# A change to a kernel

A Trainium2 kernel in raw Bass. Each change is traced through the code before it is run; then its result is given, and at the end why.

## The inputs

From the reference program:

~~~python
D_MODEL = 1024
BATCH = 1
SEQ = 256
DEPTH = 2
CHUNK = 64
Q_BLOCK = 128
NORM_EPS = 1e-6
RWKV_HEADS = 8
RWKV_HEAD_DIM = 64
RWKV_WIDTH = RWKV_HEADS * RWKV_HEAD_DIM
DECAY_LORA = 64
ICLR_LORA = 64
GATE_LORA = 128
DECAY_SCALE = math.exp(-0.5)
LNX_EPS = 64e-5
MLA_HEADS = 8
Q_LORA = 384
KV_LORA = 256
QK_NOPE = 64
QK_ROPE = 32
V_HEAD = 64
ROPE_THETA = 10000.0
D_FF = 2816
N_EXPERTS = 8
TOP_K = 2
D_FF_EXPERT = 3584
N_DENSE = (DEPTH + 1) // 2
N_MOE = DEPTH // 2
SHIFT_SIZES = (RWKV_WIDTH, RWKV_WIDTH, RWKV_WIDTH, DECAY_LORA, ICLR_LORA, GATE_LORA)
REST_SIZES = (Q_LORA, KV_LORA, QK_ROPE, D_MODEL, D_MODEL)
SHIFT_WIDTH = sum(SHIFT_SIZES)
IN_WIDTH = SHIFT_WIDTH + sum(REST_SIZES)
HEAD_DIM = 64
A_HEADS = 8
IDX_HEADS = 4
IDX_DIM = 64
TOPK_MAX = 256
B_HEADS = 4
B_VDIM = 2 * HEAD_DIM
D_A = A_HEADS * HEAD_DIM
D_B = B_HEADS * B_VDIM
FFN_HIDDEN = -(-8 * D_MODEL // (3 * 256)) * 256
EPS = 1e-6
DENSE_Q_BLOCK = 128
SPARSE_Q_BLOCK = 32
POS_OFFSET_MAX = 4096
def setup_inputs(seed=0):
    out = dict(first_inputs(seed))
    for name, value in second_inputs(seed + 1).items():
        if name != "x":
            out[name + "_2"] = value
    return out
def setup_inputs(seed=0):
    import zlib
    import numpy as np
    out = dict(_drawn_inputs(seed))
    spreads = {}
    factors = {'a0': 3.275,
     'k_k': 4.222,
     'lnx_g': 3.534,
     'lnx_b': 4.752,
     'q_norm': 7.506,
     'kv_norm': 3.501,
     'router_b': 3.096,
     'a_q_norm_2': 8.0,
     'a_k_norm_2': 8.0,
     'idx_k_norm_2': 3.684,
     'b_q_norm_2': 4.416,
     'b_k_norm_2': 4.991,
     'b_subln_2': 3.488}
    for name, (base, spread) in spreads.items():
        noise = np.random.default_rng([zlib.crc32(name.encode()), seed]).standard_normal(out[name].shape)
        drawn = base * np.exp(spread * noise) if base else spread * noise
        out[name] = __import__('jax').numpy.asarray(drawn.astype(out[name].dtype))
    for name, factor in factors.items():
        out[name] = (out[name] * factor).astype(out[name].dtype)
    return out
~~~

## The kernel

This version passes the check below. Parts that the changes do not touch are left out, as marked.

~~~python
import math
from contextlib import ExitStack
import numpy as np
import concourse.bass as bass
import concourse.mybir as mybir
F32 = mybir.dt.float32
I32 = mybir.dt.int32
ALU = mybir.AluOpType
ACT = mybir.ActivationFunctionType
AX = mybir.AxisListType
P = 128
T = 256
TT = T // P
D = 1024
KD = D // P
# ... lines 16 to 36 left out
NJ = 6
# ... lines 38 to 162 left out
        self.before, self.per = list(self.done), per
# ... lines 164 to 167 left out
def build(nc, A, out):
    ctx = ExitStack()
    with ctx:
        def sb(name, shape, dt=F32):
            return ctx.enter_context(nc.sbuf_tensor(name, shape, dt))
        def sem(name):
            return ctx.enter_context(nc.semaphore(name))
# ... lines 175 to 178 left out
        ones = sb("ones", [P, P])
# ... lines 180 to 187 left out
        mod = sb("mod", [P, 24])
# ... lines 189 to 199 left out
        bank = [ctx.enter_context(nc.psum_tensor(f"bank{i}", [P, 512], F32)) for i in range(NB)]
        accum = ctx.enter_context(nc.psum_tensor("accum", [P, KD, T], F32))
        area = [b[:, :] for b in bank] + [accum[:, 2 * i:2 * i + 2, :].rearrange("p j t -> p (j t)") for i in range(4)]
# ... lines 203 to 206 left out
        dve_step, act_step = sem("dve_step"), sem("act_step")
        silu_ready = sem("silu_ready")
        acc_full = sem("acc_full")
# ... lines 210 to 249 left out
        x_squared, squares_added = sem("x_squared"), sem("squares_added")
        state_ready = sem("state_ready")
        tanh_w = sem("tanh_w")
        up_in = sem("up_in")
        vectors_in, vectors_first = sem("vectors_in"), sem("vectors_first")
        vectors_zeroed = sem("vectors_zeroed")
        x_in = sem("x_in")
        x_ready = sem("x_ready")
        yg_ready = sem("yg_ready")
        ysub = sem("ysub")
        sent, heard, used_banks = {}, {}, {}
        def one(name):
            sent[name] = sent.get(name, 0) + 1
            return 1
# ... lines 264 to 267 left out
            def next_of(name, per=1):
                k = heard[who, name] = heard.get((who, name), 0) + per
                return k
            def read_out(key):
                b, k, per = used_banks[key]
                return drained[b], count(k + 1, per)
            def full(key):
                b, k, per = used_banks[key]
                return filled[b], count(k + 1, per)
            def stepped():
                steps[0] += 1
                return steps[0]
            return reg, count, next_of, read_out, full, stepped
        def psum_of(key):
            return area[used_banks[key][0]]
        def reader_of(key):
            return drained[used_banks[key][0]]
# ... lines 285 to 291 left out
        def c(name, lo=0, hi=None):
            a, w = CONST[name]
            return con[:, a + lo:a + (w if hi is None else hi)]
# ... lines 295 to 300 left out
        def col1(l, name, j=0, n=1):
            i = V1[name] + j
            return pv[:, l, i:i + n]
# ... lines 304 to 331 left out
        sq = h
# ... lines 333 to 347 left out
        wide_at = y_at + NJ * D
# ... lines 349 to 352 left out
        pick_out = sh[:, 6:12, :]
# ... lines 354 to 357 left out
        hid_e = sg[:, 0:12, :].rearrange("p (j b) t -> p j (b t)", j=NJ)
        copies = [sg[:, 12:16, :].rearrange("p (b m) t -> p b (m t)", b=2), up]
        def hidT(j, lo, hi):
            return h[:, 2 * j:2 * j + 2, :].rearrange("p m t -> p (m t)")[:, lo:hi] if j < 4 else \
                qa[:, 2 * j - 8:2 * j - 6, :].rearrange("p m t -> p (m t)")[:, lo:hi]
# ... lines 363 to 369 left out
        def y_of(j):
            return W4[:, y_at + j * D:y_at + (j + 1) * D]
# ... lines 372 to 383 left out
        xg, sqg = tiles(18, 8), sg[:, 0:8, :]
        picked, placed, unpicked = words(16), words(16), words(16)
        keys, ranks, ids, key_of, left, most, more, need = (words(8) for _ in range(8))
        upto, before, base, nth_at, nth_rank = (words(8) for _ in range(5))
# ... lines 388 to 408 left out
        def _(pe):
# ... lines 410 to 412 left out
            def mm(o, lhsT, rhs, start=True, stop=True, last=False, skip=False):
                ins = nc.tensor.matmul(o, lhsT, rhs, start=start, stop=stop, skip_group_check=skip)
                if wide_release and not last:
                    ins.then_inc(wide_used[wide_release.pop(0)], 1)
                elif release and not last:
                    ins.then_inc(ring_used[release.pop(0)], 1)
                return ins
            def take(key):
                b, k, per = used_banks[key] = banks.next()
                if k or per:
                    pe.wait_ge(drained[b], count(k, per))
                return bank[b], filled[b]
# ... lines 425 to 446 left out
            def piece(kc, n=None):
# ... lines 448 to 450 left out
                return s, (lambda k0, lo, hi: ring[:, s, k0 * n + lo:k0 * n + hi])
# ... lines 452 to 455 left out
            def sumsq(tag, groups, src=sq, take=take):
                pe.wait_ge(squared, next_of("squared"))
                for g, js in enumerate(groups):
                    t, f = take(tag + (g,))
                    contract(t[:, 0:T], len(js), lambda k: ones[:, :], lambda k: src[:, js[k], :]).then_inc(f, 1)
# ... lines 461 to 465 left out
            def mod_piece(l, i, q):
                s, w = piece(8)
                for k in range(KD):
                    g = 32 * (k % 4)
                    ins = mm(accum[g:g + 32, mod_at[l, i], :], cpad[:, k, 11 - q:43 - q], w(k, 0, 256),
                             q == 0 and k < 4, q == 11 and k >= 4, last=q == 11 and k == KD - 1, skip=True)
# ... lines 472 to 474 left out
            def mod_columns(l, i, at=None):
                at = mod_at[l, i] + 1 if at is None else at
                pe.wait_ge(mod_copied, next_of("mod_copied"))
                for m in range(2):
                    ins = mm(accum[:, at, 12 * m:12 * m + 12], mod_rows[l, i][:, m * P:(m + 1) * P],
                             c("pick_q"), last=True, skip=True)
                ins.then_inc(mod_full, 1)
            def attention(tag, q_of, k_of, v_of, rows, take_scores, beside=None):
# ... lines 483 to 500 left out
                for hd in range(n):
# ... lines 502 to 514 left out
                    mm(o, v_of(hd, 0), pT[:, hd % 2, 0:T], True, False, last=True, skip=True)
                    mm(t[rows(hd), P:T], v_of(hd, 1), pT[:, hd % 2, T:T + P], False, True, last=True,
                       skip=True).then_inc(f, 1)
            def first_norm_sums(tag):
                place = []
                def pair(p):
# ... lines 521 to 523 left out
                    pe.wait_ge(x_squared, next_of("x_squared"))
                    for k in (2 * p, 2 * p + 1):
                        ins = mm(t[:, 0:T], ones[:, :], sq[:, k, :], k == 0, k == KD - 1, last=k == KD - 1)
                    if p == 3:
                        ins.then_inc(f, 1)
                return pair
            def zeroed_columns(key, take=take):
                t, f = take(key)
                mm(t[:, 0:TT], zeros, con[:, 0:TT], True, False, skip=True)
                return t, f
            def column_sums(t, k, src, by, final=False):
                for a in range(TT):
                    ins = mm(t[:, a:a + 1], src[:, k, a * P:(a + 1) * P], by, False, final, last=final, skip=True)
                return ins
# ... lines 538 to 543 left out
            def norm_sums(tag, take=take, single=False):
                def pair(p):
# ... lines 546 to 548 left out
                    one_ = ones[:, 0:1]
                    if single:
                        pe.wait_ge(squares_added, next_of("squares_added"))
                        column_sums(t, 0, sq, one_)
                        pe.wait_ge(x_squared, next_of("x_squared", 4))
                        column_sums(t, 6, sq, one_)
                        pe.wait_ge(x_squared, next_of("x_squared"))
                    else:
                        pe.wait_ge(squares_added, next_of("squares_added"))
                        column_sums(t, 0, sq, one_)
                        column_sums(t, 1, sq, one_)
                        pe.wait_ge(x_squared, next_of("x_squared", 3))
                        column_sums(t, 4, sq, one_)
# ... lines 562 to 567 stand in the diff
            def two_norm_sums():
                def pair(p):
# ... lines 570 to 584 stand in the diff
                return pair
            def normed_h(k):
                pe.wait_ge(h_ready, next_of("h_ready"))
# ... lines 588 to 597 left out
            def project(tag, kt, src, pair=None):
                n = 2048 // kt
                for q in range(D // n):
                    s, w = piece(kt)
                    for m in range(n // P):
# ... lines 603 to 605 left out
                        if pair and at in (2, 4, 6):
                            pair(at // 2 - 1)
                    release.append(s)
                if pair:
                    pair(3)
# ... lines 611 to 622 left out
            def ffn_down(key, b):
                s2, w2 = piece(2)
                for k in range(2):
                    pe.wait_ge(*read_out(key + (k,)))
                    for m in range(KD):
                        mm(accum[:, m, :], w2(k, m * P, m * P + P), hid[:, b, k, :], False, False,
                           last=(k == 1 and m == KD - 1), skip=True)
                release.append(s2)
            def ffn_last(key, b, pair):
                s2, w2 = piece(2)
                for k in range(2):
                    pe.wait_ge(*read_out(key + (k,)))
                for m in range(KD):
                    for k in range(2):
                        ins = mm(accum[:, m, :], w2(k, m * P, m * P + P), hid[:, b, k, :], False, k == 1,
                                 last=(k == 1 and m == KD - 1), skip=True)
                    if m % 2:
                        ins.then_inc(acc_full, one("acc_full"))
                    if pair and m > 4 and m % 2:
                        pair(m // 2 - 2)
                release.append(s2)
                for p in (2, 3) if pair else ():
                    pair(p)
            def fold_mods():
                t, f = take(("mods",))
                pe.wait_ge(mod_used[23 % 3], 8)
                for n in range(24):
                    w, q = divmod(n, 12)
                    g = 32 * (q % 4)
                    ins = mm(t[g:g + 32, w * T:(w + 1) * T], cpad[:, KD, 11 - q:43 - q], mod_part[:, n, :], q < 4, q >= 8,
                             last=True, skip=True)
                ins.then_inc(f, 1)
            def folded_columns():
                pe.wait_ge(*read_out(("mods",)))
                t, f = take(("mod_columns",))
                for w in range(2):
                    for m in range(2):
                        ins = mm(t[:, 24 * w + 12 * m:24 * w + 12 * m + 12], mods_rows[:, w * T + m * P:w * T + (m + 1) * P],
                                 c("pick_q"), last=True, skip=True)
                ins.then_inc(f, 1)
            def ffn(key, rows, pair):
                n, mods = FF // FW, key == ("ffn", 0)
                for i in range(n):
# ... lines 666 to 670 left out
                    for b in range(0 if i else 4):
                        mm(accum[:, 2 * b:2 * b + 2, :].rearrange("p m t -> p (m t)"), zeros, con[:, 0:512],
                           True, False, skip=True)
# ... lines 674 to 677 left out
                ffn_last(key + (n - 1,), (n - 1) % 2, pair)
# ... lines 679 to 684 left out
            def turn_picks(n):
                t, f = take_at(("picks", n), 4 + n % 2)
                for j in range(2):
                    for a in range(TT):
# ... lines 689 to 697 stand in the diff
                for a in range(TT):
                    for g in range(2):
# ... lines 700 to 711 left out
                mm(t[:, 0:4], ones[0:64, :], small[0:64, 0:4], last=True).then_inc(f, 1)
# ... lines 713 to 716 left out
                mm(t[:, 8:16], ones[:, :], router["sel"](0), False, True, last=True)
                mm(t[:, 16:24], ones[:, :], router["sel"](0), True, False, last=True)
                mm(t[:, 16:24], ones[:, :], router["sel"](1), False, True, last=True).then_inc(f, 1)
# ... lines 720 to 726 left out
                way = [pe.value_load(place_ids[0:1, EXPERTS + q:EXPERTS + q + 1], min_val=0, max_val=EXPERTS - 1)
                       for q in range(NJ)]
                pe.wait_ge(grouped, next_of("grouped"))
                def gather_dynamic(k):
                    t, f = take_at(("dynamic", k), 4 + k % 2)
                    contract(t[:, 0:NJ * STRIP].rearrange("p (j i) -> p j i", i=STRIP), TT,
                             lambda a: h_nat[:, a, k * P:(k + 1) * P], lambda a: first_slots(pick_in[:, a, :]))
                    contract(t[:, NJ * STRIP:NDYN * STRIP], TT,
                             lambda a: h_nat[:, a, k * P:(k + 1) * P], lambda a: pick_in[:, a, LATE:]).then_inc(f, 1)
                gather_dynamic(0)
                def weights(n, s):
# ... lines 738 to 741 left out
                    if q < NJ:
                        return w[:, bass.ds(way[q] * WAYS, WAYS)]
                    return copies[n % 2][:, q - SPARE, :]
                for n, (kind, i, k) in enumerate(PIECES):
# ... lines 746 to 752 left out
                    for j in range(NJ):
                        key = ("e" + kind, i, j) if kind != "d" else ("ed", i, k // 4, j)
                        if first:
                            if kind == "d" and k == 0:
                                if i == CHUNKS_E - 1:
                                    for m in range(j + 1 if j else 0, min(j + 2, NJ)):
# ... lines 759 to 762 left out
                        for c4 in range(4):
# ... lines 764 to 768 left out
                            ins = mm(o[r, 0:WAYS], tokens, weights(n, s), first, last, last=last and c4 == 3, skip=True)
# ... lines 770 to 781 left out
                for j in range(NJ):
                    pe.wait_ge(*read_out(("ed", CHUNKS_E - 1, 0, j)))
                for m in range(KD):
# ... lines 785 to 793 stand in the diff
            pe.wait_ge(ident_in, next_of("ident_in", 16))
            pe.wait_ge(c_in, next_of("c_in", 16))
            t, f = take(("c",))
# ... lines 797 to 823 left out
            for l in range(2):
                rest_at, mods_at, held = [0], [0], [None]
                def rest_tile():
# ... lines 827 to 832 left out
                    lo, M, at = tile
                    t, f = take_upper(("in", l, at))
                    contract(t[0:M, 0:T], KD, lambda k: w(k, lo, lo + M), lambda k: h[:, k, :]).then_inc(f, 1)
# ... lines 836 to 856 left out
                for _, n, ms in B1_PIECES:
                    s, w = piece(8, n)
                    for lo, M, at in ms:
                        t, f = take(("in", l, at))
                        contract(t[0:M, 0:T], KD, lambda k: w(k, lo, lo + M),
                                 lambda k: h[:, k, :] if i else normed_h(k)).then_inc(f, 1)
                        if lo:
# ... lines 864 to 947 left out
                for ch in range(NCH):
# ... lines 949 to 973 left out
                    for hd in range(HEADS):
# ... lines 975 to 977 left out
                        mm(o, Bn[rc, a, hc], U[rc, a, hc], True, False, last=True, skip=True)
                        ins = mm(o, Kn[rc, a, hc], Vn[rc, a, hc], False, True, last=True, skip=True)
# ... lines 980 to 984 left out
                for a in range(TT):
                    ts = [take(("yl", l, 2 * a + cp)) for cp in range(2)]
                    for hd in range(HEADS):
# ... lines 988 to 991 left out
                        for cp, rc in halves:
                            mm(ts[cp][0][r, at], U[rc, a, hc], RB4[a][rc, i, :], True, False, last=True, skip=True)
                        for cp, rc in halves:
                            ins = mm(ts[cp][0][r, at], Vn[rc, a, hc], RK4[a][rc, i, :], False, True, last=True, skip=True)
# ... lines 996 to 1023 left out
                for i in range(4):
                    t, f = take(("kn_", l, i))
                    for k in range(2):
                        for half in range(2):
                            at = (2 * i + half) * P
                            ins = mm(t[64 * half:64 * half + 64, 0:T], w(k, at, at + 64), qa[:, 3 + k, :], k == 0, k == 1,
                                     last=k == 1, skip=True)
# ... lines 1031 to 1057 left out
                else:
                    pe.wait_ge(router_in, next_of("router_in", 32))
                    t, f = take(("logit_parts",))
                    for k in range(KD):
                        r = slice(STRIP * (k % 4), STRIP * (k % 4 + 1))
# ... lines 1063 to 1069 stand in the diff
                    pe.wait_ge(squared, next_of("squared"))
                    sums(("hn", l, g), blk, n, sq2, take_beside)
                def head_turns(i):
# ... lines 1073 to 1106 left out
                def gate_tiles(tag, hd):
                    for m in GATES_AT[tag][hd + 1]:
# ... lines 1109 to 1112 left out
                        lo = m % 2 * P
                        contract(t[:, 0:T], KD, lambda k: w(k, lo, lo + P), lambda k: h[:, k, :]).then_inc(f, 1)
# ... lines 1115 to 1118 left out
                def beside_a(hd):
                    gate_tiles("A", hd)
                    if hd == 0:
                        pe.wait_ge(squared, next_of("squared"))
                        sums(("yb2", l), ones[:, :], 4, sq2, take_beside)
                for _, n, kind in B2_PIECES:
# ... lines 1125 to 1137 left out
                    elif kind == "idx":
                        t, f = take(("tr", l, 10))
                        for k in range(KD):
                            for half in range(2):
                                ins = mm(t[64 * half:64 * half + 64, 0:T], w(k, 0, 64), h[:, k, :], k == 0, k == KD - 1,
                                         last=k == KD - 1, skip=True)
# ... lines 1144 to 1176 left out
                pe.wait_ge(*read_out(("A", l, "o", 7)))
                project(("ua", l), 4, oA2)
                pe.wait_ge(merged, next_of("merged"))
# ... lines 1180 to 1186 stand in the diff
                    t, f = take(("out", a, g))
                    for i in range(4):
                        ins = nc.tensor.transpose(t[:, i * P:(i + 1) * P], x[:, g * 4 + i, a * P:(a + 1) * P], ident)
                    ins.then_inc(f, 1)
        @block.scalar
        def _(act):
            reg, count, next_of, read_out, full, stepped = counts_of("act")
            def fn(o, i, f, **kw):
                return nc.scalar.activation(o, i, f, **kw)
            def square_pair(p):
                fn(sq[:, 2 * p:2 * p + 2, :], x[:, 2 * p:2 * p + 2, :], ACT.Square).then_inc(x_squared, one("x_squared"))
# ... lines 1198 to 1218 left out
            def table_of_roots():
                fn(ncol[:, 9:10], ones[:, 0:1], ACT.Sqrt)
            def projected_squares(name, l):
# ... lines 1222 to 1226 left out
                for k in (6, 7):
                    act.wait_ge(*read_out((name, l, k)))
# ... lines 1229 to 1237 stand in the diff
                    fn(h[:, j, :], h[:, j, :], ACT.Identity, bias=shifts[:, j:j + 1]).then_inc(h_ready, one("h_ready"))
            def attention(tag, beside=None):
# ... lines 1240 to 1303 left out
            def mod_copy(l, i):
                act.wait_ge(mod_summed, next_of("mod_summed"))
                fn(mod_rows[l, i], accum[:, mod_at[l, i], :], ACT.Copy).then_inc(mod_copied, one("mod_copied"))
# ... lines 1307 to 1316 left out
            for l in range(2):
# ... lines 1318 to 1326 left out
                shift_h(mod[:, 0:8])
# ... lines 1328 to 1347 left out
                def lora():
                    for j in range(RJ):
                        act.wait_ge(*full(("w", l, j)))
                        nc.scalar.activation(dec[:, j, :], psum_of(("w", l, j))[:, 0:T], ACT.Sigmoid, bias=col1(l, "w0", j)
                                             ).then_inc(reader_of(("w", l, j)), 1)
                    for j in range(RJ):
                        act.wait_ge(*full(("a", l, j)))
                        nc.scalar.activation(icl[:, j, :], psum_of(("a", l, j))[:, 0:T], ACT.Sigmoid, bias=col1(l, "a0", j)
# ... lines 1356 to 1360 left out
                for i, m in enumerate([at for _, _, ms in B1_PIECES for _, _, at in ms]):
# ... lines 1362 to 1370 left out
                    elif i == 6:
# ... lines 1372 to 1374 left out
                        fn(sqk[:, :, :], kk[:, :, :], ACT.Square).then_inc(squared, one("squared"))
# ... lines 1376 to 1411 left out
                for ch in range(NCH):
# ... lines 1413 to 1424 left out
                    if ch == 1:
                        act.wait_ge(*read_out(("in", l, 18)))
                        fn(sqa[:, :, :], qa[:, 0:5, :], ACT.Square).then_inc(squared, one("squared"))
# ... lines 1428 to 1437 left out
                fn(ysq[:, :, :], yT[:, :, :], ACT.Square).then_inc(squared, one("squared"))
# ... lines 1439 to 1457 left out
                shift_h(mod[:, 0:8])
# ... lines 1459 to 1461 left out
                else:
# ... lines 1463 to 1481 left out
                    for k in range(KD):
                        t = psum_of(("dynamic", k))
                        act.wait_ge(*full(("dynamic", k)))
                        fn(first_slots(hgT[:, k, :]), t[:, 0:NJ * STRIP].rearrange("p (j i) -> p j i", i=STRIP), ACT.Copy)
                        fn(hgT[:, k, LATE:], t[:, NJ * STRIP:NDYN * STRIP], ACT.Copy).then_inc(reader_of(("dynamic", k)), 1)
                    act.wait_ge(weighted, next_of("weighted"))
                    for kind, i in PHASES:
                        if kind == "g":
                            for j in range(NJ if i else 0):
                                act.wait_ge(*full(("eht", i - 1, j)))
                                fn(hidT(j, 0, FE), psum_of(("eht", i - 1, j)), ACT.Copy).then_inc(reader_of(("eht", i - 1, j)), 1)
                            for j in range(NJ):
                                act.wait_ge(*full(("eg", i, j)))
                                fn(hid_e[:, j, :], psum_of(("eg", i, j)), ACT.Silu).then_inc(reader_of(("eg", i, j)), 1)
                            if not i:
                                for q in range(3):
                                    act.wait_ge(*full(("picks", q)))
                                    fn(pick_out[:, 2 * q:2 * q + 2, :], psum_of(("picks", q)).rearrange("p (j t) -> p j t", t=T),
                                       ACT.Copy).then_inc(reader_of(("picks", q)), 1)
                    for j in range(NJ):
                        act.wait_ge(*full(("eht", CHUNKS_E - 1, j)))
                        fn(hidT(j, 0, FE), psum_of(("eht", CHUNKS_E - 1, j)), ACT.Copy).then_inc(reader_of(("eht", CHUNKS_E - 1, j)), 1)
# ... lines 1504 to 1513 stand in the diff
                if l:
                    column_roots(("m1", l, 0), 0)
                def head_squares(i):
                    g, n = HN_GROUPS[i]
                    fn(sq2[:, 0:n, :], qk[:, g:g + n, :], ACT.Square).then_inc(squared, one("squared"))
# ... lines 1519 to 1607 left out
                fn(sq2[:, :, :], oB2[:, :, :], ACT.Square).then_inc(squared, one("squared"))
# ... lines 1609 to 1614 left out
            next_of("x_ready", 4)
# ... lines 1616 to 1626 left out
        def _(dve):
# ... lines 1628 to 1630 left out
            def tt(o, a, b, op):
                return V.tensor_tensor(o, a, b, op)
            def ts(o, a, s1, s2=None, op0=ALU.mult, op1=ALU.add):
                return V.tensor_scalar(o, a, s1, s2, op0, op1) if s2 is not None else V.tensor_scalar(o, a, s1, None, op0)
            def stt(o, a, s, b, op0, op1):
                return V.scalar_tensor_tensor(out=o, in0=a, scalar=s, in1=b, op0=op0, op1=op1)
# ... lines 1637 to 1653 left out
            def full_norm(key, dst, gains, done, name, first=False):
# ... lines 1655 to 1659 left out
                for j in range(KD):
                    stt(dst[:, j, :], x[:, j, :], gains[:, j:j + 1], by, MUL, MUL).then_inc(done, one(name))
                if not first:
                    rows_read(key)
            def add_squares(p, both=False, more=1, until=2):
                tiles = [sq, sqg] if both else [sq]
                if p == 0 or p > until:
                    return
                dve.wait_ge(x_squared, next_of("x_squared", len(tiles) * (2 if p == 1 else 1)))
                for t in tiles:
# ... lines 1670 to 1676 stand in the diff
                if p == 2:
                    for t in tiles:
                        ins = tt(t[:, 0, :], t[:, 0, :], t[:, 1, :], ADD)
                    ins.then_inc(squares_added, one("squares_added"))
                    next_of("x_squared", more * len(tiles))
            def mod_sum(dst, l, i, first=0, last=12, nth=None, at=None):
                dve.wait_ge(mod_full, nth or mod_nth[l, i])
                at = mod_at[l, i] + 1 if at is None else at
                halves = accum[:, at, 0:24].rearrange("p (m q) -> p q m", m=2)[:, first:last, :]
                tt(dst[:, 2 * first:2 * last].rearrange("p (q m) -> p q m", m=2), halves,
                   col1(l, f"ada_b{i}", 2 * first, 2 * (last - first)).rearrange("p (q m) -> p q m", m=2), ADD
                   ).then_inc(dve_step, 1)
                dve.wait_ge(dve_step, stepped())
            def modulation(l, i):
                if l and not i:
                    V.tensor_copy(mod[:, :], mod_next[:, :]).then_inc(dve_step, 1)
                    dve.wait_ge(dve_step, stepped())
                elif l:
                    V.tensor_copy(mod[:, :], mod_last[:, :]).then_inc(dve_step, 1)
                    dve.wait_ge(dve_step, stepped())
                elif i:
                    mod_sum(mod, l, i)
                else:
                    mod_sum(mod, 0, 0, 0, MOD_NOW, 1, 3)
                stt(gain[:, :], mod[:, 8:16], 1.0, col1(l, ("norm_mix", "norm_ffn")[i], 0, 8), ADD, MUL
                    ).then_inc(dve_step, 1)
                dve.wait_ge(dve_step, stepped())
            def attention(tag, lam=None, beside=None):
                sm, pb, pT, oT, mask, scale, n, comps = attention_plan(tag)
                def scaled(u):
# ... lines 1707 to 1709 left out
                    stt(sm[:, b, :], t[:, 0:384], scale, mask, MUL, ADD).then_inc(reader_of(tag + ("s", u)), 1)
# ... lines 1711 to 1715 left out
                def normed(u):
# ... lines 1717 to 1722 left out
                    if comps == 2 and u % 2:
# ... lines 1724 to 1726 left out
                        stt(p0[:, 0:P], p[:, 0:P], r[:, 0:1], p0[:, 0:P], MUL, ADD)
                        stt(p0[:, P:3 * P], p[:, P:3 * P], r[:, 1:2], p0[:, P:3 * P], MUL, ADD).then_inc(probs, one("probs"))
# ... lines 1729 to 1761 left out
            def part_of_mod(n):
                b = n % 3
                dve.wait_ge(mod_loaded[b], (n // 3 + 1) * 16)
                for k in range(KD):
                    w, by, to = mod_in[b][:, k * T:(k + 1) * T], cpad[:, k, 11:12], mod_part[:, n, :]
                    ins = stt(to, w, by, to, MUL, ADD) if k else ts(to, w, by)
# ... lines 1768 to 1771 left out
            def folded_sums():
                dve.wait_ge(*full(("mod_columns",)))
                t = psum_of(("mod_columns",))
                for w, dst in enumerate((mod_next, mod_last)):
                    ins = tt(dst[:, :].rearrange("p (q m) -> p q m", m=2),
                             t[:, 24 * w:24 * w + 24].rearrange("p (m q) -> p q m", m=2),
                             col1(1, f"ada_b{w}", 0, 24).rearrange("p (q m) -> p q m", m=2), ADD)
# ... lines 1779 to 1796 left out
            def add_y(i, n):
                for j in range(NJ):
                    dve.wait_ge(*full(("ed", i, n, j)))
                    t, y = psum_of(("ed", i, n, j)), y_of(j)[:, n * 512:(n + 1) * 512]
# ... lines 1801 to 1820 left out
            def on_picks(a, static, dyn, own, op):
# ... lines 1822 to 1829 left out
                tt(dst, dst if own else over(c("row"), NJ), each(dyn[:, a, 0:NJ], STRIP), op)
                dst = pick_in[:, a, LATE:].rearrange("p (s i) -> p s i", i=STRIP)
                return tt(dst, dst if own else over(c("row"), 3), each(dyn[:, a, NJ:NDYN], STRIP), op)
            def route():
                index = c("index")
                ts(unpicked, picked, -UNSEL, UNSEL + 1.0, MUL, ADD).then_inc(selected, one("selected"))
                dve.wait_ge(selected, sent["selected"])
# ... lines 1837 to 1859 left out
                dve.wait_ge(grouped, sent["grouped"])
# ... lines 1861 to 1905 left out
            dve.wait_ge(cpad_zeroed, sent["cpad_zeroed"])
# ... lines 1907 to 1909 left out
            def rotary_angles():
# ... lines 1911 to 1914 left out
                for b in range(2):
                    for k, (add_turn, add_angle) in enumerate(((0.25, math.pi / 2), (0.0, 0.0))):
# ... lines 1917 to 1926 left out
                        stt(o, n_, -TWO_PI_HI, o, MUL, ADD).then_inc(dve_step, 1)
                        dve.wait_ge(dve_step, stepped())
                        stt(o, n_, -(TWO_PI - TWO_PI_HI), o, MUL, ADD).then_inc(dve_step, 1)
# ... lines 1930 to 1943 left out
            for l in range(2):
# ... lines 1945 to 1954 left out
                dve.wait_ge(scaled_h, sent["scaled_h"])
# ... lines 1956 to 1992 left out
                stt(k_, bon[:, :, :], 1.0, k_, ADD, MUL).then_inc(dve_step, 1)
# ... lines 1994 to 2011 left out
                dve.wait_ge(values_ready, sent["values_ready"])
# ... lines 2013 to 2062 left out
                def latent_norms():
                    inverse_root([("qa", l, 0), ("qa", l, 1)], rs, 2)
                    for j in range(5):
                        g = col1(l, "q_norm", j) if j < 3 else col1(l, "kv_norm", j - 3)
                        ins = stt(qa[:, j, :], qa[:, j, :], g, rs[:, j // 3, :], MUL, MUL)
                    ins.then_inc(qnormed, one("qnormed"))
                for ch in range(NCH):
# ... lines 2070 to 2077 left out
                    dve.wait_ge(state_ready, sent["state_ready"])
# ... lines 2079 to 2094 left out
                for g in range(2):
# ... lines 2096 to 2098 left out
                    stt(y, t[:, 0:512].rearrange("p (j t) -> p j t", t=T), -1.0 / 64, y, MUL, ADD).then_inc(reader_of(("ymean", l, g)), 1)
# ... lines 2100 to 2120 left out
                def gated_tiles(ms):
                    for m in ms:
# ... lines 2123 to 2125 left out
                def beside_head(hd):
                    if hd == 0:
# ... lines 2128 to 2130 left out
                        for j in range(RJ):
                            ins = ts(yT[:, j, :], yT[:, j, :], col1(l, "lnx_g", j), col1(l, "lnx_b", j))
# ... lines 2133 to 2151 left out
                for m in range(KD):
                    dve.wait_ge(*full(("wo", l, m)))
                    t = psum_of(("wo", l, m))
                    stt(x[:, m, :], t[:, 0:T], mod[:, 16 + m:17 + m], x[:, m, :], MUL, ADD).then_inc(reader_of(("wo", l, m)), 1)
                    if m in (4, 6):
                        add_squares(m // 2 - 1, more=2)
# ... lines 2158 to 2163 left out
                else:
# ... lines 2165 to 2187 left out
                    stt(tied, nth_tied, 2.0, tied, ALU.is_le, MUL).then_inc(dve_step, 1)
# ... lines 2189 to 2192 left out
                    for kind, i in PHASES:
                        if kind == "u":
                            for j in range(NJ):
                                dve.wait_ge(*full(("eu", i, j)))
                                dve.wait_ge(*read_out(("eg", i, j)))
                                tt(hid_e[:, j, :], psum_of(("eu", i, j)), hid_e[:, j, :], MUL).then_inc(reader_of(("eu", i, j)), 1)
# ... lines 2199 to 2217 stand in the diff
                    full_norm(("m1", l, 0), h, col2(l, "attn_norm", 0, 8), h_ready, "h_ready")
                else:
                    inverse_columns(("m1", 0, 0))
                    inverse_columns(("nf", 0), 4)
                    by = rows_of(("m1", 0, 0))
                    for j in range(KD):
                        stt(h[:, j, :], xg[:, j, :], col2(0, "attn_norm", j), by, MUL, MUL
# ... lines 2225 to 2227 left out
                    for j in range(KD):
                        ins = tt(x[:, j, :], xg[:, j, :], by, MUL)
# ... lines 2230 to 2238 left out
                def selection_scores(lo, hi, a):
                    s = sc[:, lo:hi]
                    ts(s, rl[:, 0, lo:hi], iwt[:, a, 0:1]).then_inc(dve_step, 1)
                    dve.wait_ge(dve_step, stepped())
                    for hd in range(1, 4):
                        stt(s, rl[:, hd, lo:hi], iwt[:, a, hd:hd + 1], s, MUL, ADD).then_inc(dve_step, 1)
                        dve.wait_ge(dve_step, stepped())
                    tt(s, s, c("causal", lo, hi), ADD).then_inc(dve_step, 1)
                    dve.wait_ge(dve_step, stepped())
                    V.tensor_copy(wk[:, lo:hi], s).then_inc(dve_step, 1)
                    dve.wait_ge(dve_step, stepped())
                m8 = small[:, 48:56]
                def selection_rounds(lo, hi, first, last):
                    for r in range(first, last):
                        V.max(m8, wk[:, lo:hi]).then_inc(dve_step, 1)
                        dve.wait_ge(dve_step, stepped())
                        if r < K_SEL // 8 - 1:
                            V.match_replace(wk[:, lo:hi], m8, wk[:, lo:hi], GONE).then_inc(dve_step, 1)
                            dve.wait_ge(dve_step, stepped())
                def selection_pick(lo, hi):
                    pick(sc[:, lo:hi], m8[:, 7:8], K_SEL, gt[:, lo:hi], eq[:, lo:hi], cs_[:, lo:hi], 28)
# ... lines 2260 to 2277 left out
                for part, (g, n) in enumerate(HN_GROUPS):
                    dve.wait_ge(rooted, next_of("rooted"))
                    for i in range(g, g + n):
                        name = ("a_q_norm" if i < 4 else "a_k_norm" if i < 8 else None if i < 10 else "idx_k_norm"
                                if i == 10 else "b_q_norm" if i < 15 else "b_k_norm")
                        if name:
                            ins = stt(qk[:, i, :], qk[:, i, :], col2(l, name), rs2[:, i - g, :], MUL, MUL)
                    ins.then_inc(headscaled, one("headscaled"))
                    dve.wait_ge(headscaled, sent["headscaled"])
# ... lines 2287 to 2306 left out
                def beside_a(hd):
                    if hd == 4:
# ... lines 2309 to 2311 left out
                        for j in range(4):
                            ins = stt(oB2[:, j, :], oB2[:, j, :], small[:, 10:11], rs2[:, j, :], MUL, MUL)
# ... lines 2314 to 2331 left out
                for m in range(KD):
                    dve.wait_ge(*full(("wo2", l, m)))
                    t = psum_of(("wo2", l, m))
                    tt(x[:, m, :], t[:, 0:T], x[:, m, :], ADD).then_inc(reader_of(("wo2", l, m)), 1)
                    if m in (4, 6):
                        add_squares(m // 2 - 1, more=2)
# ... lines 2338 to 2349 stand in the diff
            reg, count, next_of, read_out, full, stepped = counts_of("sp")
            slots, wide_until = Turns(SLOTS), {}
# ... lines 2352 to 2434 left out
        def _(pool):
# ... lines 2436 to 2442 left out
            for l in range(2):
# ... lines 2444 to 2450 left out
                vector_in(l, V1["norm_final"], tiled(A["norm_final"]))
# ... lines 2452 to 2481 left out
        for (who, name), k in heard.items():
            assert k == sent.get(name, k), (who, name, k, sent.get(name))
_INS = ['x', 'c', 'positions', 'ada_w', 'ada_b', 'norm_mix', 'norm_ffn', 'norm_final', 'w_in', 'tshift_mu', 'w0',
# ... lines 2485 to 2504 left out
~~~

## The check

Each version is built for the chip and then run in the instruction-level simulator with its race detector on. The run must end, and the outputs must be finite and agree with the reference within bounds. A version can fail by a data race, a semaphore race, a deadlock, NaN or inf, wrong values, a read of memory that it has not written, or a refusal by the build. The simulator fills memory that was never written with NaN and refuses most reads of bytes that still belong to an earlier tile. The race detector takes semaphore waits and drains, with what follows from them, as order. Queue order serves between TensorE's matmuls and transposes, except in the row-tile case below; on another engine it does not order a compute instruction's write after an earlier compute instruction's read, whatever the distance. It also counts as data races, when nothing orders them, two engines on one PSUM bank and 32-partition quadrant, reads included; two matmuls from different row tiles of one tiling mode into one bank and quadrant; and two Pool instructions in which different Q7 cores both read or both write the same 16 partitions, the cores being counted from each operand's start partition. A wait on an engine's compute instruction covers its earlier compute instructions. Most reads of SBUF or PSUM bytes last written under another tensor's name are refused, padding included.

## Change 1, to the kernel above

~~~diff
--- before.py
+++ after.py
@@ -562,6 +562,7 @@
                         column_sums(t, 5, sq, one_)
                         pe.wait_ge(x_squared, next_of("x_squared"))
                         column_sums(t, 6, sq, one_)
+                        pe.wait_ge(x_squared, next_of("x_squared"))
                     column_sums(t, 7, sq, one_, True).then_inc(f, 1)
                     norm_rows(tag, 2, take)
                 return pair
@@ -570,15 +571,14 @@
                     if p < 3:
                         return
                     (t0, f0), (t1, f1) = zeroed_columns(("nf", 0)), zeroed_columns(("m1", 0, 0))
-                    pe.wait_ge(x_squared, next_of("x_squared", 8))
-                    for k in (6, 7, 0):
-                        if k == 0:
-                            pe.wait_ge(squares_added, next_of("squares_added"))
+                    pe.wait_ge(squares_added, next_of("squares_added"))
+                    for k, squares in ((0, 6), (6, 2), (7, 2)):
+                        pe.wait_ge(x_squared, next_of("x_squared", squares))
                         column_sums(t1, k, sq, c("eps", 0, 1))
-                        ins = column_sums(t1, k, sqg, ones[:, 0:1], k == 0)
+                        ins = column_sums(t1, k, sqg, ones[:, 0:1], k == 7)
                     ins.then_inc(f1, 1)
-                    for k in (6, 7, 0):
-                        ins = column_sums(t0, k, sq, ones[:, 0:1], k == 0)
+                    for k in (0, 6, 7):
+                        ins = column_sums(t0, k, sq, ones[:, 0:1], k == 7)
                     ins.then_inc(f0, 1)
                     norm_rows(("m1", 0), 2)
                     norm_rows(("nf",), 6)
@@ -689,9 +689,9 @@
                         at = (2 * n + j) * P
                         ins = nc.tensor.transpose(t[:, j * T + a * P:j * T + (a + 1) * P], pick_in[:, a, at:at + P], ident)
                 ins.then_inc(f, 1)
-            def combine(m):
+            def combine(m, o):
                 for j in range(NJ):
-                    ins = mm(accum[:, m, :], y_of(j)[:, m * P:(m + 1) * P], pick_out[:, j, :], j == 0, j == NJ - 1,
+                    ins = mm(o, y_of(j)[:, m * P:(m + 1) * P], pick_out[:, j, :], j == 0, j == NJ - 1,
                              last=j == NJ - 1, skip=True)
                 return ins
             def experts(norm):
@@ -785,9 +785,13 @@
                     if m == 4:
                         for j in range(NJ):
                             pe.wait_ge(*read_out(("ed", CHUNKS_E - 1, 1, j)))
-                    ins = combine(m)
-                    if m % 2:
-                        ins.then_inc(acc_full, one("acc_full"))
+                    if m == KD - 1:
+                        t, f = take(("last_tile",))
+                        combine(m, t[:, 0:T]).then_inc(f, 1)
+                    else:
+                        ins = combine(m, accum[:, m, :])
+                        if m % 2 or m == KD - 2:
+                            ins.then_inc(acc_full, one("acc_full"))
                     if m in (3, 5, 7):
                         norm(m // 2 - 1)
                 norm(3)
@@ -1063,7 +1067,7 @@
                         ins = mm(t[r, 0:T], rt[:, k * STRIP:(k + 1) * STRIP], normed_h(k), k < 4, k >= 4, last=True, skip=True)
                     ins.then_inc(f, 1)
                     experts(two_norm_sums())
-                pe.wait_ge(x_ready, next_of("x_ready", 4))
+                pe.wait_ge(x_ready, next_of("x_ready", 5))
             for l in range(2):
                 def head_sums(i):
                     g, n = HN_GROUPS[i]
@@ -1180,7 +1184,7 @@
                 project(("wo2", l), 8, mrg2, norm_sums(("m2", l), take_beside, True))
                 ffn(("ffn2", l), ("m2", l, "rows"), norm_sums(("m1", 1)) if l == 0 else None)
                 if l == 0:
-                    pe.wait_ge(x_ready, next_of("x_ready", 4))
+                    pe.wait_ge(x_ready, next_of("x_ready", 5))
             for g in range(2):
                 pe.wait_ge(x_ready, next_of("x_ready", 2))
                 for a in range(TT):
@@ -1229,9 +1233,12 @@
                     fn(sq[:, k, :], x[:, k, :], ACT.Square).then_inc(x_squared, one("x_squared"))
             def x_squares():
                 table_of_roots()
-                for p in range(4):
+                for p in range(3):
                     act.wait_ge(x_ready, next_of("x_ready"))
                     square_pair(p)
+                for k in (6, 7):
+                    act.wait_ge(x_ready, next_of("x_ready"))
+                    fn(sq[:, k, :], x[:, k, :], ACT.Square).then_inc(x_squared, one("x_squared"))
             def shift_h(shifts):
                 for j in range(KD):
                     act.wait_ge(scaled_h, next_of("scaled_h"))
@@ -1504,10 +1511,14 @@
                 if l == 0:
                     x_squares()
             table_of_roots()
-            for p in range(4):
+            for p in range(3):
                 act.wait_ge(x_ready, next_of("x_ready"))
                 square_pair(p)
                 fn(sqg[:, 2 * p:2 * p + 2, :], xg[:, 2 * p:2 * p + 2, :], ACT.Square).then_inc(x_squared, one("x_squared"))
+            for k in (6, 7):
+                act.wait_ge(x_ready, next_of("x_ready"))
+                fn(sq[:, k, :], x[:, k, :], ACT.Square).then_inc(x_squared, one("x_squared"))
+                fn(sqg[:, k, :], xg[:, k, :], ACT.Square).then_inc(x_squared, one("x_squared"))
             column_roots(("m1", 0, 0), 0, 2)
             column_roots(("nf", 0), 4)
             for l in range(2):
@@ -1670,7 +1681,7 @@
                     ins = tt(t[:, 0:2, :], t[:, 0:2, :], t[:, 2 * p:2 * p + 2, :], ADD)
                 if until == 1:
                     ins.then_inc(squares_added, one("squares_added"))
-                    next_of("x_squared", 2)
+                    next_of("x_squared", 3)
                     return
                 ins.then_inc(dve_step, 1)
                 dve.wait_ge(dve_step, stepped())
@@ -2199,19 +2210,31 @@
                         elif kind == "d":
                             for n in range(2):
                                 add_y(i, n)
-                for m in range(KD):
+                for m in range(KD if l == 0 else 0):
                     if m % 2 == 0:
                         dve.wait_ge(acc_full, next_of("acc_full"))
                     ins = stt(x[:, m, :], accum[:, m, :], mod[:, 16 + m:17 + m], x[:, m, :], MUL, ADD)
-                    if m % 2 and l:
+                    if m % 2 or m == 6:
+                        ins.then_inc(x_ready, one("x_ready"))
+                    if m == 5:
+                        add_squares(1, until=1)
+                for ms in ((0, 1), (2, 3), (4, 5), (6,), (7,)) if l else ():
+                    if ms == (7,):
+                        dve.wait_ge(*full(("last_tile",)))
+                        stt(x[:, 7, :], psum_of(("last_tile",))[:, 0:T], mod[:, 23:24], x[:, 7, :], MUL, ADD
+                            ).then_inc(reader_of(("last_tile",)), 1)
+                        dve.wait_ge(*read_out(("last_tile",)))
+                    else:
+                        dve.wait_ge(acc_full, next_of("acc_full"))
+                        for m in ms:
+                            ins = stt(x[:, m, :], accum[:, m, :], mod[:, 16 + m:17 + m], x[:, m, :], MUL, ADD)
                         ins.then_inc(dve_step, 1)
                         dve.wait_ge(dve_step, stepped())
-                        for j in (m - 1, m):
-                            ins = ts(xg[:, j, :], x[:, j, :], col1(0, "norm_final", j))
-                    if m % 2:
-                        ins.then_inc(x_ready, one("x_ready"))
-                    if m in (5, 7):
-                        add_squares(m // 2 - 1, l == 1, until=1 + l)
+                    for m in ms:
+                        ins = ts(xg[:, m, :], x[:, m, :], col1(0, "norm_final", m))
+                    ins.then_inc(x_ready, one("x_ready"))
+                    if ms[-1] in (5, 6):
+                        add_squares(ms[-1] - 4, True, 2)
                 dve.wait_ge(x_ready, sent["x_ready"])
             for l in range(2):
                 if l:
@@ -2338,12 +2361,12 @@
                 dve.wait_ge(*read_out(("wo2", l, 7)))
                 full_norm(("m2", l, 0), h, col2(l, "ffn_norm", 0, 8), h_ready, "h_ready")
                 ffn(("ffn2", l))
-                for p in range(4):
-                    dve.wait_ge(acc_full, next_of("acc_full"))
-                    tt(x[:, 2 * p:2 * p + 2, :], x[:, 2 * p:2 * p + 2, :], accum[:, 2 * p:2 * p + 2, :], ADD
-                       ).then_inc(x_ready, one("x_ready"))
-                    if l == 0 and p > 1:
-                        add_squares(p - 1, until=1)
+                for lo, hi in ((0, 2), (2, 4), (4, 6), (6, 7), (7, 8)) if l == 0 else ((0, 2), (2, 4), (4, 6), (6, 8)):
+                    if lo != 7:
+                        dve.wait_ge(acc_full, next_of("acc_full"))
+                    tt(x[:, lo:hi, :], x[:, lo:hi, :], accum[:, lo:hi, :], ADD).then_inc(x_ready, one("x_ready"))
+                    if l == 0 and hi == 6:
+                        add_squares(1, until=1)
                 dve.wait_ge(x_ready, sent["x_ready"])
         @block.sync
         def _(sp_):
~~~

### Trace

1. Hunks in order.
- `norm_sums`: one more `x_squared` wait before `column_sums(t, 7, ...)`, in the branch that is not `single`.
- `two_norm_sums`: order becomes k = 0, 6, 7 with `x_squared` waits 6, 2, 2. The stop flag moves to k = 7.
- `combine(m, o)`: the output is a parameter.
- Expert tail: m = 7 goes to a rotated bank `("last_tile",)`. `acc_full` is now raised at m = 1, 3, 5, 6.
- PE: two `x_ready` waits go from 4 to 5.
- ACT: `x_squares` and the expert squares take three pairs and then tiles 6 and 7 singly.
- `add_squares` with `until == 1`: it skips 3 counts, was 2.
- DVE: the `l == 0` loop signals at m = 6 too. A new loop serves `l == 1`. The `ffn2` residual splits its last pair for `l == 0`.

2. Do the `x_ready` totals agree? In layer 0 of the first loop, DVE sends at m = 1, 3, 5, 6, 7, which is 5. In layer 1, the five tuples of `ms` send 5. `ffn2` sends 5 for l = 0 and 4 for l = 1. The sum is 19.
- PE hears 5 + 5 at the end of the first loop's two passes, 5 after `ffn2` l = 0, then 2 + 2. That is 19.
- ACT hears 3 + 2 in `x_squares` for l = 0, 3 + 2 in the expert squares, and the closing `next_of("x_ready", 4)`. The call after `ffn2` l = 0 is in left-out lines; `x_squares()` there gives 5 and 19 in all. Nothing printed contradicts it.

3. `x_squared` on the one-tensor path. ACT sends 1, 2, 3 for the pairs, 4 for tile 6 and 5 for tile 7. DVE's `add_squares(1, until=1)` waits 2, so sq tiles 0 to 3 are written, then adds tiles 2:4 into 0:2 and skips 3: total 5. PE waits `squares_added`, sums tiles 0 and 1, waits 3 for tiles 4 and 5, waits 1 more for tile 6, and the new wait reaches 5 before tile 7. Every read is covered. The `single` branch keeps 4 + 1. Its producer's pairs stand in left-out lines, but tiles 6 and 7 were already single there, which fits 5 counts.

4. `x_squared` on the two-tensor path. ACT sends sq and sqg for pairs 0, 1, 2 (6), then sq6, sqg6, sq7, sqg7 (10).
- At `ms == (4, 5)` DVE calls `add_squares(1, True, 2)`: the wait is 2·2 = 4, covering pairs 0 and 1 of both.
- At `(6,)` it calls `add_squares(2, True, 2)`: wait 2 more, total 6, covering pair 2 of both. Then tile 0 += tile 1, `squares_added`, and a skip of 2·2 = 4. Total 10.
- PE: `squares_added`, then 6, 8, 10. At 8 both tile 6 squares exist, at 10 both tile 7 squares do.

The sum is 0 (holding tiles 0 to 5) plus 6 and 7, as before.

5. Could these waits form a cycle? `add_squares(2, ...)` runs before DVE handles `(7,)`. It needs x_squared ≥ 6, and ACT needs only x_ready up to tile pair 2, already sent. PE's combine of m = 7 does not wait on squares; `norm(0)` to `norm(2)` hit `if p < 3: return`. `norm(3)` comes after the last combine. No loop.

6. `acc_full` in the expert pass. PE raises it at 1, 3, 5 and 6, four times. DVE waits for it on `(0,1)`, `(2,3)`, `(4,5)`, `(6,)`, four times. The layer-0 loop waits at m = 0, 2, 4, 6 against the four odd m of `ffn_last`. In `ffn2` l = 0, `if lo != 7` leaves four waits, and the fourth comes after m = 7, so accum tiles 6 and 7 are both complete when read.

7. Does the early signal at m = 6 allow a bank conflict? accum tiles 6 and 7 share one 2 KiB bank. Had m = 7 still gone there, DVE's read of tile 6 would meet PE's write. It does not: `combine(m, t[:, 0:T])` writes a bank from `take`, outside `accum`. The collision rule in the Trainium skill's PSUM page is respected.

8. The new bank. `take` waits on `drained[b]` for the previous use. By m = 4 PE has also waited for all the final `ed` read-outs. The group starts at j = 0 and ends at j = 5, all with the same 128-partition operands, and `.then_inc(f, 1)` sits on the final matmul. DVE waits `full(("last_tile",))`, reads 256 columns, and increments the reader once. Later takes of that bank wait for this drain, and DVE reaches it without needing any later PE work. Since `Turns` is not printed in full, whether anything assumes a bank number after this point cannot be read; printed code reaches rotated banks by key only.

9. Same-engine order on x[7]. The `stt` increments `drained`, DVE waits `read_out(("last_tile",))`, then `ts` reads x[7] for xg[7]. This wait is needed, because the Vector engine page says queue drain does not make read-after-write safe. For other tuples the `dve_step` increment sits on the last `stt` and covers the earlier one. `x_ready` sits on the `ts`, covering the xg write, and x was waited for already. `mod[:, 23:24]` equals 16 + 7.

10. In layer 0 the `stt` itself carries `x_ready` at m = 6 and m = 7; ACT squares each tile after its own count. DVE's closing `dve.wait_ge(x_ready, sent["x_ready"])` remains.

11. Do earlier writes disturb readers? ACT's sq[6] is `h[:, 6, :]`, part of `hidT(3)`, read by the `ed` matmuls. Those precede every combine in PE order, and acc_full follows them. sqg[6] is in `sg`, where `hid_e` lived; its turned copies were consumed by the same matmuls. The new overlap is DVE writing xg[6] while combine(7) still reads `y_of(j)[:, 896:1024]` and `pick_out`. Where `tiles(18, 8)` lies is not printed. xg[0] to xg[5] were already written beside combines of later m under the old signals, and those combines read all six y rows and the whole of `pick_out`. An overlap confined to xg[6] would require an odd offset; none is visible.

12. Next writers. h is rewritten only after `inverse_columns` for both m1 and nf. f1 comes after the t1 column sums and f0 after all column sums, so PE's reads of sq and sqg are over. PE's wait for five `x_ready` protects accum reads, including tile 6.

13. Flags: `column_sums(..., k == 7)` stops both columns at the last contribution, for t1 after sqg and for t0 after sq. The zeroing matmul starts each group once. Operand shapes and memories are legal: DVE reads one PSUM tensor in each `stt`.

14. Weighing: all counters balance, and the arithmetic is unchanged apart from the order of summation. The riskiest new access is DVE's read of accum tile 6 while PE computes tile 7, closed by `combine(m, t[:, 0:T])` into a bank that `take` guards. The remaining doubt is in unseen aliasing of xg and the unseen ACT call. The forecast is a pass.

Verdict before the run: it passes the check (chance of passing: 88 in 100).

### Result

The version passed the check.

## Why change 1 passed

A near version failed with a data race:

~~~text
PsumBankConflict: PSUM bank conflict (core 0): DVE READ(accum) and the earlier PE WRITE(accum) both use PSUM bank 7, partitions 0-31, and nothing orders them: the earlier instruction is PE instruction #2233 and engine DVE is only synchronized with PE instructions through #2231.
Prior Instruction I-2747 :  PE Matmult out=[dt.float32@accum_set+1792:[[2048, 128], [1, 256]]] in=[dt.float32@w4_set+256:[[20480, 128], [1, 256]], dt.float32@ring_set+3968:[[12288, 128], [1, 128]]] start_tensor_calc=False stop_tensor_calc=True tile_size=(128, 128) tile_position=(0, 0)  update:S[acc_full]++1
[cut]
~~~

From that version to this one (the hunks that bear on the fault; 2 others are left out):

~~~diff
--- before.py
+++ after.py
@@ -636,6 +636,6 @@
                     for k in range(2):
                         ins = mm(accum[:, m, :], w2(k, m * P, m * P + P), hid[:, b, k, :], False, k == 1,
-                                 last=(k == 1 and m >= KD - 2), skip=True)
-                    if m % 2 or pair and m == 6:
+                                 last=(k == 1 and m == KD - 1), skip=True)
+                    if m % 2:
                         ins.then_inc(acc_full, one("acc_full"))
                     if pair and m > 4 and m % 2:
@@ -690,7 +690,7 @@
                         ins = nc.tensor.transpose(t[:, j * T + a * P:j * T + (a + 1) * P], pick_in[:, a, at:at + P], ident)
                 ins.then_inc(f, 1)
-            def combine(m):
+            def combine(m, o):
                 for j in range(NJ):
-                    ins = mm(accum[:, m, :], y_of(j)[:, m * P:(m + 1) * P], pick_out[:, j, :], j == 0, j == NJ - 1,
+                    ins = mm(o, y_of(j)[:, m * P:(m + 1) * P], pick_out[:, j, :], j == 0, j == NJ - 1,
                              last=j == NJ - 1, skip=True)
                 return ins
@@ -786,7 +786,11 @@
                         for j in range(NJ):
                             pe.wait_ge(*read_out(("ed", CHUNKS_E - 1, 1, j)))
-                    ins = combine(m)
-                    if m % 2 or m == 6:
-                        ins.then_inc(acc_full, one("acc_full"))
+                    if m == KD - 1:
+                        t, f = take(("last_tile",))
+                        combine(m, t[:, 0:T]).then_inc(f, 1)
+                    else:
+                        ins = combine(m, accum[:, m, :])
+                        if m % 2 or m == KD - 2:
+                            ins.then_inc(acc_full, one("acc_full"))
                     if m in (3, 5, 7):
                         norm(m // 2 - 1)
@@ -2208,20 +2211,29 @@
                             for n in range(2):
                                 add_y(i, n)
-                for ms in ((0, 1), (2, 3), (4, 5), (6,), (7,)):
-                    dve.wait_ge(acc_full, next_of("acc_full"))
+                for m in range(KD if l == 0 else 0):
+                    if m % 2 == 0:
+                        dve.wait_ge(acc_full, next_of("acc_full"))
+                    ins = stt(x[:, m, :], accum[:, m, :], mod[:, 16 + m:17 + m], x[:, m, :], MUL, ADD)
+                    if m % 2 or m == 6:
+                        ins.then_inc(x_ready, one("x_ready"))
+                    if m == 5:
+                        add_squares(1, until=1)
+                for ms in ((0, 1), (2, 3), (4, 5), (6,), (7,)) if l else ():
+                    if ms == (7,):
+                        dve.wait_ge(*full(("last_tile",)))
+                        stt(x[:, 7, :], psum_of(("last_tile",))[:, 0:T], mod[:, 23:24], x[:, 7, :], MUL, ADD
+                            ).then_inc(reader_of(("last_tile",)), 1)
+                        dve.wait_ge(*read_out(("last_tile",)))
+                    else:
+                        dve.wait_ge(acc_full, next_of("acc_full"))
+                        for m in ms:
+                            ins = stt(x[:, m, :], accum[:, m, :], mod[:, 16 + m:17 + m], x[:, m, :], MUL, ADD)
+                        ins.then_inc(dve_step, 1)
+                        dve.wait_ge(dve_step, stepped())
                     for m in ms:
-                        ins = stt(x[:, m, :], accum[:, m, :], mod[:, 16 + m:17 + m], x[:, m, :], MUL, ADD)
-                    if l:
-                        if len(ms) == 1:
-                            ins.then_inc(x_added, one("x_added"))
-                            dve.wait_ge(x_added, sent["x_added"])
-                        else:
-                            ins.then_inc(dve_step, 1)
-                            dve.wait_ge(dve_step, stepped())
-                        for m in ms:
-                            ins = ts(xg[:, m, :], x[:, m, :], col1(0, "norm_final", m))
+                        ins = ts(xg[:, m, :], x[:, m, :], col1(0, "norm_final", m))
                     ins.then_inc(x_ready, one("x_ready"))
-                    if m == 5 or l and m == 6:
-                        add_squares(1 if m == 5 else 2, l == 1, 2, 1 + l)
+                    if ms[-1] in (5, 6):
+                        add_squares(ms[-1] - 4, True, 2)
                 dve.wait_ge(x_ready, sent["x_ready"])
             for l in range(2):
@@ -2351,5 +2363,6 @@
                 ffn(("ffn2", l))
                 for lo, hi in ((0, 2), (2, 4), (4, 6), (6, 7), (7, 8)) if l == 0 else ((0, 2), (2, 4), (4, 6), (6, 8)):
-                    dve.wait_ge(acc_full, next_of("acc_full"))
+                    if lo != 7:
+                        dve.wait_ge(acc_full, next_of("acc_full"))
                     tt(x[:, lo:hi, :], x[:, lo:hi, :], accum[:, lo:hi, :], ADD).then_inc(x_ready, one("x_ready"))
                     if l == 0 and hi == 6:
~~~

The risky place is `accum` tiles 6 and 7. Each holds 256 fp32 columns, so the pair fills one 2 KiB bank. The near version raised `acc_full` at m = 6 in `ffn_last` and in the expert pass, and DVE consumed that signal at once.

The message fits `ffn_last`. Its output offset 1792 is 7 × 256, tile 7. The stop flag and the right operand at offset 256 match k = 1. DVE was ordered only through PE #2231, while #2233 wrote tile 7. That the DVE read was of tile 6 is likely; which residual loop issued it is not named.

This version signals there only under `if m % 2:`. The fourth signal follows tile 7, and the readers take four, through `if m % 2 == 0:` and `if lo != 7:`. In the expert pass the signal at m = 6 stays, but tile 7 goes to `take(("last_tile",))` through `combine(m, t[:, 0:T])`, and DVE waits `full(("last_tile",))` before reading it. The near version's expert collision was not run separately.

The deciding rule is in the message and in the PSUM page: two engines on one bank and quadrant need an order, reads included, even at different columns. The page measured this on trn2 as an error with bad data.

The trace in hindsight. The forecast was right. Steps 6 and 7 decided it: four `acc_full` signals for four waits, the `ffn_last` one after both tiles, and the expert tile 7 outside `accum`. The 19 `x_ready` and the 5 and 10 `x_squared` counts recompute. Step 2 rested on a left-out ACT call, step 3 on unseen producers for the `single` branch, step 8 on `Turns`, and step 11 on where `tiles(18, 8)` lies. The pass settles these doubts for the checker only.

To carry over. When a completion signal is split so a reader starts one tile earlier, check whether the next tile still being written shares that tile's PSUM bank. Check every producer of the signal, here both `ffn_last` and `combine`.
